# A change to a kernel

A Trainium2 kernel in raw Bass. Each change is traced through the code before it is run; then its result is given, and at the end why.

## The inputs

From the reference program:

~~~python
D_MODEL = 1024
BATCH = 1
SEQ = 512
DEPTH = 1
CHUNK = 64
EPS = 1e-6
D_RNN = 1024
RNN_BLOCKS = 8
RNN_BW = D_RNN // RNN_BLOCKS
CONV_W = 4
RG_C = 8.0
GLA_HEADS = 4
GLA_DK = 128
GLA_DV = 256
GLA_RANK = 16
GLA_TAU = 16.0
N_EXPERTS = 128
TOP_K = 8
D_EXPERT = 256
D_SHARED = 256
ROUTED_SCALE = 2.5
MOE_BLOCK = 64
IN_SPLITS = (D_RNN, D_RNN, GLA_HEADS * GLA_DK, GLA_HEADS * GLA_DK, GLA_HEADS * GLA_DV, GLA_HEADS * GLA_DV, GLA_RANK, D_MODEL, D_MODEL)
N_IN = 2 * D_RNN + 2 * GLA_HEADS * GLA_DK + 2 * GLA_HEADS * GLA_DV + GLA_RANK + 2 * D_MODEL
kernel_name = 'hybrid_rglru_gla_moe_adaln_encoder'
_drawn_inputs = setup_inputs
def setup_inputs(seed: int = 0) -> dict:
    key = jax.random.key(seed)
    ks = jax.random.split(key, 32)
    L, D = DEPTH, D_MODEL
    def nrm(k, shape, scale):
        return jax.random.normal(k, shape, jnp.float32) * scale
    def gain(k, shape):
        return 1.0 + 0.02 * jax.random.normal(k, shape, jnp.float32)
    a_pow = jax.random.uniform(ks[12], (L, D_RNN), jnp.float32, minval=0.9, maxval=0.999)
    a0 = a_pow ** (1.0 / RG_C)
    rg_lambda = jnp.log(a0) - jnp.log1p(-a0)
    return {
        'x': nrm(ks[0], (BATCH, SEQ, D), 1.0),
        'c': nrm(ks[1], (BATCH, D), 1.0),
        'ada_w': nrm(ks[2], (L, D, 6 * D), 0.5 * D ** -0.5),
        'ada_b': nrm(ks[3], (L, 6 * D), 0.02),
        'norm1_g': gain(ks[4], (L, D)),
        'w_in': nrm(ks[5], (L, D, N_IN), D ** -0.5),
        'conv_w': nrm(ks[6], (L, CONV_W, D_RNN), CONV_W ** -0.5),
        'conv_b': nrm(ks[7], (L, D_RNN), 0.02),
        'rg_wa': nrm(ks[8], (L, RNN_BLOCKS, RNN_BW, RNN_BW), RNN_BW ** -0.5),
        'rg_ba': nrm(ks[9], (L, D_RNN), 0.02),
        'rg_wx': nrm(ks[10], (L, RNN_BLOCKS, RNN_BW, RNN_BW), RNN_BW ** -0.5),
        'rg_bx': nrm(ks[11], (L, D_RNN), 0.02),
        'rg_lambda': rg_lambda,
        'gla_w_up': nrm(ks[13], (L, GLA_RANK, GLA_HEADS * GLA_DK), GLA_RANK ** -0.5),
        'gla_b_up': nrm(ks[14], (L, GLA_HEADS * GLA_DK), 0.02),
        'gla_norm_g': gain(ks[15], (L, GLA_HEADS, GLA_DV)),
        'w_branch_a': nrm(ks[16], (L, D_RNN, D), D_RNN ** -0.5),
        'w_branch_b': nrm(ks[17], (L, GLA_HEADS * GLA_DV, D), (GLA_HEADS * GLA_DV) ** -0.5),
        'w_out': nrm(ks[18], (L, D, D), D ** -0.5),
        'norm2_g': gain(ks[19], (L, D)),
        'router_w': nrm(ks[20], (L, D, N_EXPERTS), D ** -0.5),
        'router_b': nrm(ks[21], (L, N_EXPERTS), 0.01),
        'exp_w_gu': nrm(ks[22], (L, N_EXPERTS, D, 2 * D_EXPERT), D ** -0.5),
        'exp_w_down': nrm(ks[23], (L, N_EXPERTS, D_EXPERT, D), D_EXPERT ** -0.5),
        'shared_w_gu': nrm(ks[24], (L, D, 2 * D_SHARED), D ** -0.5),
        'shared_w_down': nrm(ks[25], (L, D_SHARED, D), D_SHARED ** -0.5),
        'final_g': gain(ks[26], (D,)),
    }
def setup_inputs(seed=0):
    import zlib
    import numpy as np
    out = dict(_drawn_inputs(seed))
    spreads = {}
    factors = {'norm1_g': 3.348,
     'rg_ba': 49.061,
     'rg_bx': 37.958,
     'gla_b_up': 7.915,
     'gla_norm_g': 22.325,
     'final_g': 7.63,
     'conv_b': 4.903,
     'norm2_g': 6.638,
     'router_b': 4.176}
    for name, (base, spread) in spreads.items():
        noise = np.random.default_rng([zlib.crc32(name.encode()), seed]).standard_normal(out[name].shape)
        drawn = base * np.exp(spread * noise) if base else spread * noise
        out[name] = __import__('jax').numpy.asarray(drawn.astype(out[name].dtype))
    for name, factor in factors.items():
        out[name] = (out[name] * factor).astype(out[name].dtype)
    return out
~~~

## The kernel

This version passes the check below. Parts that the changes do not touch are left out, as marked.

~~~python
from contextlib import ExitStack
import concourse.bass as bass
from concourse import mybir
ALU = mybir.AluOpType
ACT = mybir.ActivationFunctionType
F32 = mybir.dt.float32
BF16 = mybir.dt.bfloat16
U32 = mybir.dt.uint32
AX_X = mybir.AxisListType.X
P = 128
T = 512
TT = T // P
D = 1024
KT = D // P
NC = 512
CHUNK = 64
NCHUNK = T // CHUNK
HEADS = 4
DK = 128
DV = 256
RANK = 16
RNN_BLOCKS = 8
CONV_W = 4
RG_C = 8.0
EPS = 1e-6
E = 128
TOP_K = 8
DE = 256
MOE_BLOCKS = (T * TOP_K - E) // P + E
UNROLL, SPAN = 3, 6
SPANS = -(-MOE_BLOCKS // (UNROLL * SPAN))
TABLE = SPANS * SPAN * UNROLL + UNROLL
ROUTED_SCALE = 2.5
BANKS = 8
W_RX, W_RG, W_Q, W_K, W_V, W_OG, W_LR, W_GA, W_GB = 0, 1024, 2048, 2560, 3072, 4096, 5120, 5136, 6160
# ... lines 36 to 70 left out
def layer_program(nc, x, c, ada_w, ada_b, norm1_g, w_in, conv_w, conv_b, rg_wa, rg_ba, rg_wx, rg_bx,
# ... lines 72 to 74 left out
    J = {name: n for n, (name, _) in enumerate(jobs)}
    emptied_by = [engine for _, engine in jobs]
    emptied_n = [emptied_by[:n + 1].count(emptied_by[n]) for n in range(len(jobs))]
    with ExitStack() as ctx:
        def sb(name, shape, dt=F32, where=ctx):
            return where.enter_context(nc.sbuf_tensor(name, shape, dt))
        def sem(name):
            return ctx.enter_context(nc.semaphore(name))
        psum = ctx.enter_context(nc.psum_tensor("psum", [P, BANKS, NC], F32))
        u2_dram = nc.dram_tensor("u2_rows", (T, D), F32, kind="Internal").ap()
        sum_dram = nc.dram_tensor("expert_sum", (T + P, D), F32, kind="Internal").ap()
# ... lines 86 to 129 left out
        CW, CB, BA, BX, LAM, GN = 0, 32, 40, 48, 56, 64
        mix.close()
        moe = ExitStack()
        w_gu = sb("w_gu", [P, UNROLL, KT, 2 * DE], F32, moe)
        w_dn = sb("w_dn", [P, UNROLL, 2, D], F32, moe)
        u2T = sb("u2T", [P, KT, T], F32, moe)
        xg = sb("xg", [P, UNROLL, D], F32, moe)
        xT = sb("xT", [P, KT, P], F32, moe)
        y_rows = sb("y_rows", [P, D], F32, moe)
        router = sb("router", [P, KT, E], F32, moe)
# ... lines 140 to 156 left out
        got = sb("got", [P, 8], F32, moe)
        row_idx = sb("row_idx", [P, UNROLL, 1], U32, moe)
        order_of = mods[0:1, 4, 0:TABLE].bitcast(U32)
        fresh_of = mods[0:1, 5, 0:TABLE].bitcast(U32)
        add_idx = sb("add_idx", [P, UNROLL, 1], U32, moe)
        live_count = sb("live_count", [1, 1], U32, moe)
        row_w = sb("row_w", [P, UNROLL], F32, moe)
        gate_h = sel[:, 0:2].rearrange("p a n -> p (a n)")
        h_tok = sel[:, 2:4].rearrange("p a n -> p (a n)")
        hT = mask[:, 0:2]
        live_row = xT[0:1, 0:2].rearrange("p a n -> p (a n)")[:, 0:TABLE]
        expert_row = xT[0:1, 2:4].rearrange("p a n -> p (a n)")
        fresh_row = xT[0:1, 4:6].rearrange("p a n -> p (a n)")
        sgate = xT[:, 0:2].rearrange("p a n -> p (a n)")
        sum_tok = u2T[:, :, :].rearrange("p (t a) n -> p t (a n)", a=2)
        moe.close()
# ... lines 173 to 218 left out
        xg_zero = sem("xg_zero")
        w_loaded = [sem(f"w_loaded{s}") for s in range(UNROLL)]
        pick_ready = sem("pick_ready")
        idx_psum = sem("idx_psum")
        idx_ready = sem("idx_ready")
        gathered = [sem(f"gathered{s}") for s in range(UNROLL)]
        xT_psum = sem("xT_psum")
        xT_ready = sem("xT_ready")
        gu_done = sem("gu_done")
        silu_done = sem("silu_done")
        h_ready = sem("h_ready")
        hT_psum = sem("hT_psum")
        hT_ready = sem("hT_ready")
# ... lines 232 to 243 left out
        def bank(name):
            return psum[:, J[name] % BANKS, :]
        def wait_job(eng, name):
            eng.wait_ge(job_done, J[name] + 1)
        def wait_emptied(eng, name):
            n = J[name]
            eng.wait_ge(act_emptied if emptied_by[n] == "act" else dve_emptied, emptied_n[n])
        class Own:
            def __init__(self, eng, s):
                self.eng, self.s, self.n = eng, s, 0
            def __call__(self, ins):
                self.n += 1
                ins.then_inc(self.s, 1)
            def settle(self):
                self.eng.wait_ge(self.s, self.n)
        wl = w_in[0]
        k_major = lambda w: w.rearrange("(k p) n -> p k n", p=P)
        chunks = [(("ada", i), k_major(ada_w[0])[:, :, i * NC:(i + 1) * NC], ("ada", i)) for i in range(4)]
        chunks += [(("v", n), k_major(wl)[:, :, W_V + n * NC:W_V + (n + 1) * NC], ("v", n, TT - 1)) for n in range(2)]
        chunks += [("k", k_major(wl)[:, :, W_K:W_K + NC], ("k", TT - 1)),
                   ("q", k_major(wl)[:, :, W_Q:W_Q + NC], ("q", HEADS - 1))]
        for name, col in (("rg", W_RG), ("og", W_OG)):
            chunks += [((name, n), k_major(wl)[:, :, col + n * NC:col + (n + 1) * NC], (name, 4 * n + 3)) for n in range(2)]
        for n in range(2):
            chunks += [(("rx", n), k_major(wl)[:, :, W_RX + n * NC:W_RX + (n + 1) * NC], ("rx", 4 * n + 3))]
            chunks += [(("ada", i), k_major(ada_w[0])[:, :, i * NC:(i + 1) * NC], ("ada", i)) for i in range(4 + 4 * n, 8 + 4 * n)]
        for gate, y, col, w in (("gb", "yb", W_GB, w_branch_b), ("ga", "ya", W_GA, w_branch_a)):
            for n in range(2):
                chunks += [((gate, n), k_major(wl)[:, :, col + n * NC:col + (n + 1) * NC], (gate, 4 * n + 3)),
                           ((y, n), k_major(w[0])[:, :, n * NC:(n + 1) * NC], (y, 4 * n + 3))]
        chunks += [(("out", n), k_major(w_out[0])[:, :, n * NC:(n + 1) * NC], ("out", n, TT - 1)) for n in range(2)]
        chunks += [("sgu", k_major(shared_w_gu[0]), ("sgu", TT - 1))]
        chunks += [("sdown", shared_w_down[0].rearrange("(j p) n -> p j n", p=P), ("sdown", 1, TT - 1))]
        C = {name: n for n, (name, _, _) in enumerate(chunks)}
        def chunk(name):
            return ring[:, C[name] % 2]
        def wait_chunk(eng, name):
            eng.wait_ge(chunk_in[C[name] % 2], 16 * (C[name] // 2 + 1))
        sdown_w = ring[:, C["sdown"] % 2, 0:4].rearrange("p (j a) n -> p j (a n)", j=2)
        sh_tok = ring[:, C["sdown"] % 2, 4:6].rearrange("p a (t n) -> p (a t) n", n=DE)
        shT = ring[:, C["sdown"] % 2, 6:8]
        expert_gu = exp_w_gu[0].rearrange("e (p k) f -> e p k f", k=KT)
        expert_dn = exp_w_down[0].rearrange("e (j p) n -> e p j n", p=P)
        x_rows = x[0].rearrange("(t p) d -> p t d", p=P)
        SMALL = 7
        GU, HT, IDX, Y0 = 2, 3, 4, 5
        moe_bank = lambda n: psum[:, n, :]
        def live_blocks(eng, ask=True):
            with eng.Fori(0, SPANS) as span:
                live_span = eng.value_load(live_of[0:1, bass.ds(span * (SPAN * UNROLL), 1)], min_val=0, max_val=1)
                with eng.If(live_span > 0):
                    with eng.Fori(0, SPAN) as group:
                        i = span * SPAN + group
                        for s in range(UNROLL):
                            b = i * UNROLL + s
                            if not ask:
                                yield i, s, b
                                continue
                            live = eng.value_load(live_of[0:1, bass.ds(b, 1)], min_val=0, max_val=1)
                            with eng.If(live > 0):
                                yield i, s, b
                    eng.nop()
        block = ctx.enter_context(nc.Block())
        @block.sync
        def _(sp):
            for n, (name, src, _) in enumerate(chunks):
                if n >= 2:
                    wait_job(sp, chunks[n - 2][2])
                dst = sdown_w if name == "sdown" else ring[:, n % 2]
                sp.dma_start(dst, src).then_inc(chunk_in[n % 2], 16)
            wait_job(sp, ("out", 1, TT - 1))
            wait_emptied(sp, ("out", 1, TT - 1))
            sp.wait_ge(tables_ready, 1)
            def load_expert(b, s, done=None):
                live = sp.value_load(live_of[0:1, bass.ds(b, 1)], min_val=0, max_val=1)
                with sp.If(live > 0):
                    e = sp.value_load(expert_of[0:1, bass.ds(b, 1)], min_val=0, max_val=E - 1)
                    if done is not None:
                        sp.wait_ge(y_psum, done)
                    fresh = sp.value_load(fresh_of[0:1, bass.ds(b, 1)], min_val=0, max_val=1)
                    order = sp.value_load(order_of[0:1, bass.ds(b, 1)], min_val=0, max_val=E)
                    place = order % UNROLL
                    sp.dma_start(w_gu[:, bass.ds(place, 1)].rearrange("p o k f -> p (o k) f"), expert_gu[bass.ds(e, 1)].rearrange("o p k f -> p (o k) f"),
                                 cond=fresh > 0, bounds_check="skip_entire_dma").then_inc(w_loaded[s], 16)
                    sp.dma_start(w_dn[:, bass.ds(place, 1)].rearrange("p o j n -> p (o j) n"), expert_dn[bass.ds(e, 1)].rearrange("o p j n -> p (o j) n"),
                                 cond=fresh > 0, bounds_check="skip_entire_dma").then_inc(w_loaded[s], 16)
            for b in range(UNROLL):
                load_expert(b, b)
            for i, s, b in live_blocks(sp, ask=False):
                load_expert(b + UNROLL, s, 2 * b + 4)
            sp.wait_ge(experts_done, 1)
            sp.dma_start(sum_tok, sum_dram[0:T].rearrange("(t p) d -> p t d", p=P)).then_inc(sum_in, 16)
# ... lines 336 to 340 left out
        def _(pool):
            count = Own(pool, pool_own)
            def own(ins):
                count(ins)
                count.settle()
# ... lines 346 to 379 left out
            def step(n):
                if not isinstance(n, int) or n > 0:
                    pool.wait_ge(step_done, n)
                pool.tensor_tensor(step_word[:], ones[0:1, 0:1], ones[0:1, 0:1], ALU.mult).then_inc(step_done, 1)
            def gather(b, s, n):
                pool.wait_ge(idx_ready, b + 1)
                step(n)
                pool.indirect_dma_start(xg[:, s], None, u2_dram, bass.IndirectOffsetOnAxis(row_idx[:, s], 0),
                                        bounds_check=T - 1, oob_is_err=False).then_inc(gathered[s], 16)
            gather(0, 0, 0)
            gather(1, 1, 1)
            for i, s, b in live_blocks(pool):
                pool.wait_ge(xT_psum, 2 * b + 2)
                gather(b + 2, (s + 2) % UNROLL, 2 * b + 2)
                pool.wait_ge(scattered, 16 * b + 16)
                pool.wait_ge(y_ready, 2 * b + 4)
# ... lines 396 to 404 left out
        def _(act):
# ... lines 406 to 420 left out
            act.wait_ge(small_in, 16 * SMALL)
            act.activation(c_col[:], c_col[:], ACT.Silu).then_inc(c_ready, 1)
            act.wait_ge(x_in, 16)
            for t in range(TT):
# ... lines 425 to 479 left out
            for j in range(KT):
# ... lines 481 to 483 left out
                if j < 4:
                    wait_job(act, ("ss", HEADS - 1))
                act.activation(tmpT[:, j % 4], bank(("og", j)), ACT.Silu).then_inc(act_emptied, 1)
            for n in range(2):
                for q in range(4):
# ... lines 489 to 515 left out
            act.wait_ge(h_res, TT)
            act.dma_start(router[:], k_major(router_w[0])).then_inc(router_in, 16)
            act.dma_start(bias_row[:], router_b.broadcast_to([P, E])).then_inc(router_in, 16)
            for t in range(TT):
                act.wait_ge(h_res, TT + t + 1)
                act.activation(xT[:].rearrange("p k n -> p (k n)"), x_tok[:, t], ACT.Square, accum_out=stat[:, 4 + t:5 + t]).then_inc(sums2, 1)
                act.wait_ge(sums2, t + 1)
                act.activation(rstd[:, 4 + t:5 + t], stat[:, 4 + t:5 + t], ACT.Sqrt, bias=eps[:], scale=1.0 / D).then_inc(roots2, 1)
            for t in range(TT):
                act.wait_ge(u2_ready, t + 1)
                act.dma_start(u2_dram.rearrange("(t p) d -> p t d", p=P)[:, t], tmp_tok[:, t % 2]).then_inc(u2_out[t % 2], 16)
                for g in range(2):
                    wait_job(act, ("u2T", t, g))
                    act.activation(u2T[:, 4 * g:4 * g + 4, t * P:(t + 1) * P], bank(("u2T", t, g)).rearrange("p (k n) -> p k n", k=4), ACT.Copy).then_inc(act_emptied, 1)
            for t in range(TT):
                wait_job(act, ("router", t))
                act.activation(scores[:, t], bank(("router", t))[:, 0:E], ACT.Sigmoid).then_inc(act_emptied, 1)
            act.dma_start(row_a[:], final_g.rearrange("(o d) -> o d", o=1).broadcast_to([P, D])).then_inc(fg_in, 16)
            for t in range(TT):
                wait_job(act, ("sgu", t))
                if t:
                    wait_emptied(act, ("sgu", t - 1))
                act.activation(sgate, bank(("sgu", t))[:, 0:DE], ACT.Silu).then_inc(sgate_ready, 1)
            for t in range(TT):
                wait_job(act, ("shT", t))
                act.activation(shT[:, :, t * P:(t + 1) * P], bank(("shT", t))[:, 0:2 * P].rearrange("p (j n) -> p j n", j=2), ACT.Copy).then_inc(act_emptied, 1)
            for n in range(2):
                for t in range(TT):
                    wait_job(act, ("sdown", n, t))
                    act.activation(sum_tok[:, t, n * NC:(n + 1) * NC], bank(("sdown", n, t)), ACT.Copy).then_inc(act_emptied, 1)
            wait_emptied(act, ("sdown", 1, TT - 1))
            act.dma_start(sum_dram[0:T].rearrange("(t p) d -> p t d", p=P), sum_tok).then_inc(sum_started, 16)
            def turned_rows(n):
                for g in range(2):
                    act.wait_ge(xT_psum, 2 * n + 1 + g)
                    act.activation(xT[:, 4 * g:4 * g + 4], moe_bank(g).rearrange("p (k n) -> p k n", k=4), ACT.Copy).then_inc(xT_ready, 1)
            turned_rows(0)
            act.wait_ge(tables_ready, 1)
            act.nop().then_inc(y_ready, 2)
            for i, s, b in live_blocks(act):
                act.wait_ge(gu_done, b + 1)
                act.wait_ge(h_ready, b + 1)
                act.activation(gate_h, moe_bank(GU)[:, 0:DE], ACT.Silu).then_inc(silu_done, 1)
                turned_rows(b + 1)
                act.wait_ge(idx_ready, b + 1)
                act.wait_ge(scattered, 16 * b + 16)
                for g in range(2):
                    act.wait_ge(y_psum, 2 * b + 3 + g)
                    act.activation(y_rows[:, g * NC:(g + 1) * NC], moe_bank(Y0 + g), ACT.Copy, scale=row_w[:, s:s + 1]).then_inc(y_ready, 1)
            for t in range(TT):
                act.wait_ge(h2_res, t + 1)
                act.activation(xT[:].rearrange("p k n -> p (k n)"), x_tok[:, t], ACT.Square, accum_out=stat[:, t:t + 1]).then_inc(sums3, 1)
                act.wait_ge(sums3, t + 1)
                act.activation(rstd[:, t:t + 1], stat[:, t:t + 1], ACT.Sqrt, bias=eps[:], scale=1.0 / D).then_inc(roots3, 1)
        @block.vector
        def _(dve):
            own = Own(dve, dve_own)
            tt, ts, stt = dve.tensor_tensor, dve.tensor_scalar, dve.scalar_tensor_tensor
            wait_job(dve, "vectors")
            dve.tensor_copy(vec[:], bank("vectors")[:, 0:72]).then_inc(dve_emptied, 1)
            dve.wait_ge(small_in, 16 * SMALL)
            for n in range(4):
                wait_job(dve, ("ada", n))
                tt(sh1sc1[:, n], bank(("ada", n)), sh1sc1[:, n], ALU.add).then_inc(dve_emptied, 1)
            wait_emptied(dve, ("ada", 3))
            own(stt(row_a[:], sh1sc1[:, 2:4].rearrange("p a n -> p (a n)"), 1.0, row_a[:], ALU.add, ALU.mult))
            dve.wait_ge(roots1, 1)
            own(dve.reciprocal(rstd[:, 0:TT], rstd[:, 0:TT]))
            own.settle()
            for t in range(TT):
                if t >= 2:
                    wait_job(dve, ("uT", t - 2, 1))
                own(stt(tmp_tok[:, t % 2], x_tok[:, t], rstd[:, t:t + 1], row_a[:], ALU.mult, ALU.mult))
                own.settle()
                tt(tmp_tok[:, t % 2], tmp_tok[:, t % 2], sh1sc1[:, 0:2].rearrange("p a n -> p (a n)"), ALU.add).then_inc(u_ready, 1)
            dve.wait_ge(u_ready, TT)
            for t in range(TT):
                wait_job(dve, ("gate", t))
                dve.tensor_copy(la[:, t], bank(("gate", t))).then_inc(dve_emptied, 1)
            for t in range(TT):
                dve.wait_ge(log_ready, t + 1)
                stt(la[:, t], la[:, t], 0.0, er[:, t], ALU.min, ALU.subtract).then_inc(la_ready, 1)
            dve.wait_ge(sp_ready, 1)
# ... lines 599 to 601 left out
            for t in range(TT):
                wait_job(dve, ("k", t))
                wait_emptied(dve, ("rem", t))
                tt(er[:, t], bank(("k", t)), er[:, t], ALU.mult).then_inc(dve_emptied, 1)
            wait_emptied(dve, "tot")
            for n in range(NCHUNK):
# ... lines 608 to 622 left out
            for j in range(KT):
# ... lines 624 to 631 left out
                wait_emptied(dve, ("og", j))
                tt(oT[:, j], oT[:, j], tmpT[:, j % 4], ALU.mult).then_inc(og_used, 1)
            for n in range(2):
                for q in range(4):
# ... lines 636 to 646 left out
                for q in range(4):
                    j = 4 * n + q
                    wait_emptied(dve, ("ri", j))
                    tt(xr[:, q], xr[:, q], tmpT[:, q], ALU.mult).then_inc(ri_ready, 1)
                dve.wait_ge(ri_ready, 4 * n + 4)
                for q in range(4):
# ... lines 653 to 662 left out
                    own.settle()
                    own(tt(xr[:, q], xr[:, q], t2, ALU.mult))
                    own.settle()
                    own(dve.tensor_tensor_scan(t2, tau[:, q], xr[:, q], 0.0, ALU.mult, ALU.add))
                    own.settle()
                    tt(hgT[:, j], hgT[:, j], t2, ALU.mult).then_inc(rg_done, 1)
                for i in range(4 + 4 * n, 8 + 4 * n):
                    wait_job(dve, ("ada", i))
                    tt(mods[:, i - 4], bank(("ada", i)), mods[:, i - 4], ALU.add).then_inc(dve_emptied, 1)
            for j in range(KT):
                wait_emptied(dve, ("gb", j))
                wait_job(dve, ("yb", j))
                tt(mT[:, j], bank(("yb", j)), tmpT[:, j % 4], ALU.mult).then_inc(dve_emptied, 1)
            for j in range(KT):
                wait_emptied(dve, ("ga", j))
                wait_job(dve, ("ya", j))
                if j:
                    dve.wait_ge(m_ready, j)
                tt(t1, bank(("ya", j)), tmpT[:, j % 4], ALU.mult).then_inc(dve_emptied, 1)
                wait_emptied(dve, ("ya", j))
                tt(mT[:, j], mT[:, j], t1, ALU.add).then_inc(m_ready, 1)
            for n in range(2):
                for t in range(TT):
                    wait_job(dve, ("out", n, t))
                    if n or t:
                        dve.wait_ge(h_res, TT * n + t)
                    tt(t1, bank(("out", n, t)), mods[:, n], ALU.mult).then_inc(dve_emptied, 1)
                    wait_emptied(dve, ("out", n, t))
                    tt(x_tok[:, t, n * NC:(n + 1) * NC], x_tok[:, t, n * NC:(n + 1) * NC], t1, ALU.add).then_inc(h_res, 1)
            dve.wait_ge(n2_in, 16)
            own(stt(row_a[:], mods[:, 4:6].rearrange("p a n -> p (a n)"), 1.0, row_a[:], ALU.add, ALU.mult))
            own.settle()
            for t in range(TT):
# ... lines 696 to 702 left out
                own.settle()
                tt(tmp_tok[:, t % 2], tmp_tok[:, t % 2], mods[:, 2:4].rearrange("p a n -> p (a n)"), ALU.add).then_inc(u2_ready, 1)
            dve.wait_ge(router_in, 32)
            for t in range(TT):
                wait_emptied(dve, ("router", t))
                own(tt(sel[:, t], scores[:, t], bias_row[:], ALU.add))
                own.settle()
                own(dve.max(top8[:, t], sel[:, t]))
                own.settle()
                own(dve.match_replace(slot[:, t], top8[:, t], sel[:, t], -3e38))
                own.settle()
                own(tt(mask[:, t], slot[:, t], sel[:, t], ALU.not_equal))
                own.settle()
                dve.tensor_copy(mask_b[:, t], mask[:, t]).then_inc(mask_ready, 1)
                own(tt(w_left[:, t], scores[:, t], mask[:, t], ALU.mult))
                own.settle()
                own(dve.tensor_reduce(got[:, t:t + 1], w_left[:, t], AX_X, ALU.add))
# ... lines 720 to 724 left out
            for i in range(3):
                own(dve.tensor_copy(w3[:, :, :, i], w_left[:]))
                own.settle()
                if i < 2:
                    own(tt(w_left[:], w_left[:], w3[:, :, :, i], ALU.subtract))
                    own.settle()
            for t in range(TT):
                wait_job(dve, ("sgu", t))
                dve.wait_ge(sgate_ready, t + 1)
                tt(sh_tok[:, t], sgate, bank(("sgu", t))[:, DE:2 * DE], ALU.mult).then_inc(dve_emptied, 1)
            wait_job(dve, "count")
            dve.tensor_copy(n_col[:, 0:1], bank("count")[:, 0:1]).then_inc(dve_emptied, 1)
# ... lines 737 to 744 left out
            wait_job(dve, "bstart_col")
            tt(n_col[:, 3:4], bank("bstart_col")[:, 0:1], n_col[:, 1:2], ALU.add).then_inc(dve_emptied, 1)
            wait_emptied(dve, "bstart_col")
            own(ts(n_col[:, 3:4], n_col[:, 3:4], float(P), None, ALU.mult))
# ... lines 749 to 753 left out
            for t in range(TT):
                own(tt(slot[:, t], slot[:, t], sel[:, 0], ALU.add))
            own.settle()
            own(tt(slot[:], slot[:], mask[:], ALU.mult))
            own.settle()
            own(ts(slot[:], slot[:], -1.0, None, ALU.add))
# ... lines 760 to 762 left out
            own(dve.tensor_reduce(n_col[0:1, 2:3], live_row, AX_X, ALU.add))
            own.settle()
            own(dve.tensor_copy(live_count[:], n_col[0:1, 2:3]))
            own(ts(live_of[0:1, :], bank("table")[0:1, 0:TABLE], float(E), None, ALU.is_lt))
            ts(expert_row[:, 0:TABLE], bank("table")[0:1, 0:TABLE], float(E - 1), None, ALU.min).then_inc(dve_emptied, 1)
            wait_emptied(dve, "table")
            own(dve.tensor_copy(expert_of, expert_row[:, 0:TABLE]))
            own(dve.memset(fresh_row[:, 0:1], 1.0))
            own(tt(fresh_row[:, 1:TABLE], expert_row[:, 1:TABLE], expert_row[:, 0:TABLE - 1], ALU.not_equal))
            own.settle()
            own(dve.tensor_copy(fresh_of, fresh_row[:, 0:TABLE]))
            own(dve.tensor_tensor_scan(live_row, fresh_row[:, 0:TABLE], fresh_row[:, 0:TABLE], -1.0, ALU.add, ALU.bypass))
            own.settle()
            own(dve.tensor_copy(order_of, live_row))
            dve.wait_ge(xg_zero, 2)
            own(dve.tensor_copy(pick_cols[:, :, 0:2], tok_cols[:]))
            own.settle()
            dve.nop().then_inc(tables_ready, 1)
            def pick_rows(n):
                e = dve.value_load(expert_of[0:1, bass.ds(n, 1)], min_val=0, max_val=E - 1)
                if not isinstance(n, int) or n:
                    dve.wait_ge(idx_psum, n)
                for t in range(TT):
                    own_loop = ts(pick[:, t], iota_row[:], block_start[:, bass.ds(n, 1)], slot[:, t, bass.ds(e, 1)], ALU.add, ALU.is_equal)
                    own_loop.then_inc(pick_ready, 1)
                dve.tensor_copy(pick_cols[:, :, 2:5], w3[:, :, bass.ds(e, 1), :].rearrange("p t o w -> p t (o w)")).then_inc(pick_ready, 1)
            def find_rows(n, s):
                dve.wait_ge(idx_psum, n + 1)
                dve.tensor_copy(got[:, 0:5], moe_bank(IDX)[:, 0:5]).then_inc(found, 1)
                dve.wait_ge(found, 4 * n + 1)
                stt(got[:, 5:6], got[:, 0:1], -1.0, got[:, 1:2], ALU.add, ALU.add).then_inc(found, 1)
                dve.wait_ge(found, 4 * n + 2)
                stt(got[:, 6:7], got[:, 5:6], 0.0, dummy_row[:], ALU.is_lt, ALU.mult).then_inc(found, 1)
                stt(row_w[:, s:s + 1], got[:, 2:3], got[:, 3:4], got[:, 4:5], ALU.add, ALU.add).then_inc(found, 1)
                dve.wait_ge(found, 4 * n + 4)
                tt(row_idx[:, s], got[:, 5:6], got[:, 6:7], ALU.add).then_inc(idx_ready, 1)
            dve.nop().then_inc(h_ready, 1)
            for n in range(2):
                pick_rows(n)
                find_rows(n, n)
            for i, s, b in live_blocks(dve):
                dve.wait_ge(silu_done, b + 1)
                dve.wait_ge(hT_psum, b + 1)
                tt(h_tok, gate_h, moe_bank(GU)[:, DE:2 * DE], ALU.mult).then_inc(h_ready, 1)
                pick_rows(b + 2)
                dve.wait_ge(hT_psum, b + 2)
                dve.wait_ge(y_psum, 2 * b + 2)
                dve.tensor_copy(hT, moe_bank(HT)[:, 0:2 * P].rearrange("p (j n) -> p j n", j=2)).then_inc(hT_ready, 1)
                dve.wait_ge(y_ready, 2 * b + 2)
                dve.tensor_copy(add_idx[:, s], row_idx[:, s]).then_inc(add_ready, 1)
                find_rows(b + 2, (s + 2) % UNROLL)
            dve.wait_ge(sum_in, 16)
            for t in range(TT):
                own2 = tt(sum_tok[:, t], sum_tok[:, t], g2_row, ALU.mult)
                own(own2)
                own.settle()
                tt(x_tok[:, t], x_tok[:, t], sum_tok[:, t], ALU.add).then_inc(h2_res, 1)
            dve.wait_ge(fg_in, 16)
            for t in range(TT):
                dve.wait_ge(roots3, t + 1)
                own(dve.reciprocal(rstd[:, t:t + 1], rstd[:, t:t + 1]))
                own.settle()
                stt(x_tok[:, t], x_tok[:, t], rstd[:, t:t + 1], row_a[:], ALU.mult, ALU.mult).then_inc(out_ready, 1)
        @block.tensor
        def _(pe):
            def start_job(name):
                n = J[name]
                if n >= BANKS:
                    wait_emptied(pe, jobs[n - BANKS][0])
            def end_job(ins):
                ins.then_inc(job_done, 1)
            def product(name, lhs, rhs, dst=None, tiles=KT):
                start_job(name)
                dst = bank(name) if dst is None else dst
                for k in range(tiles):
                    mm = pe.matmul(dst, lhs(k), rhs(k), start=(k == 0), stop=(k == tiles - 1))
                end_job(mm)
            def turn(name, src, tiles):
                start_job(name)
                for i, k in enumerate(tiles):
                    mm = pe.transpose(bank(name)[:, i * P:(i + 1) * P], src(k), ident[:])
                end_job(mm)
            def feature_major(name, j, weights, acts):
                product(name, lambda k: weights[:, k, (j % 4) * P:(j % 4 + 1) * P], lambda k: acts[:, k])
            def token_major(name, t, weights, acts, tiles=KT):
                product(name, lambda k: acts[:, k, t * P:(t + 1) * P], lambda k: weights[:, k], tiles=tiles)
            pe.wait_ge(consts_ready, 1)
            pe.wait_ge(rows_in, 16 * 6)
            start_job("vectors")
            end_job(pe.transpose(bank("vectors")[:, 0:72], vec_rows, ident[0:72, 0:72]))
            pe.wait_ge(c_rep_ready, 1)
            def ada(i):
                wait_chunk(pe, ("ada", i))
                product(("ada", i), lambda k: c_rep[:, k], lambda k: chunk(("ada", i))[:, k])
# ... lines 857 to 865 left out
            for t in range(TT):
                product(("gate", t), lambda k: lrT[0:RANK + 1, t * P:(t + 1) * P], lambda k: wup[0:RANK + 1, :], tiles=1)
            for n in range(2):
                wait_chunk(pe, ("v", n))
                for t in range(TT):
                    token_major(("v", n, t), t, chunk(("v", n)), uT)
            for t in range(TT):
                pe.wait_ge(la_ready, t + 1)
                product(("rem", t), lambda k: later[:], lambda k: la[:, t], tiles=1)
            start_job("tot")
            for h in range(HEADS):
                for t in range(TT):
                    at = h * NCHUNK + 2 * t
                    mm = pe.matmul(bank("tot")[:, at:at + 2], la[:, t, h * DK:(h + 1) * DK], in_chunk[:], start=True, stop=True)
            end_job(mm)
            wait_chunk(pe, "k")
            for t in range(TT):
# ... lines 883 to 886 left out
            for n in range(NCHUNK + 1):
                if n < NCHUNK:
                    t, lo = n // 2, (n % 2) * CHUNK
                    wait_emptied(pe, ("k", t))
                    for g in range(2):
                        start_job(("kv", n, g))
                        for h in range(2 * g, 2 * g + 2):
                            mm = pe.matmul(bank(("kv", n, g))[:, (h % 2) * DV:(h % 2 + 1) * DV], er[lo:lo + CHUNK, t, h * DK:(h + 1) * DK],
                                           v_tok[lo:lo + CHUNK, t, h * DV:(h + 1) * DV], start=True, stop=True)
                        end_job(mm)
                if n >= 1:
                    m = n - 1
# ... lines 899 to 901 left out
                    for j in range(KT):
                        mm = pe.matmul(bank(("o", m))[:, j * CHUNK:(j + 1) * CHUNK], state[:, m % 2, j // 2, (j % 2) * P:(j % 2 + 1) * P],
                                       qT[:, j // 2, m * CHUNK:(m + 1) * CHUNK], start=True, stop=True)
                    end_job(mm)
            for j in range(KT):
                if j % 4 == 0:
                    wait_chunk(pe, ("rg", j // 4))
                feature_major(("rg", j), j, chunk(("rg", j // 4)), uT)
            for h in range(HEADS):
                pe.wait_ge(sq_ready, h + 1)
                product(("ss", h), lambda k: ones[:], lambda k: tmpT[:, 2 * (h % 2) + k], tiles=2)
            for j in range(KT):
                if j % 4 == 0:
# ... lines 915 to 917 left out
            for n in range(2):
# ... lines 919 to 921 left out
                for j in range(4 * n, 4 * n + 4):
                    wait_emptied(pe, ("rx", j))
                    for i, name in enumerate(("ra", "ri")):
                        product((name, j), lambda k: gate_w[:, i, j], lambda k: xr[:, j % 4], tiles=1)
                for i in range(4 + 4 * n, 8 + 4 * n):
                    ada(i)
# ... lines 928 to 942 left out
                for t in range(TT):
                    token_major(("out", n, t), t, chunk(("out", n)), mT)
            for t in range(TT):
                pe.wait_ge(u2_ready, t + 1)
                for g in range(2):
                    turn(("u2T", t, g), lambda k: tmp_tok[:, t % 2, k * P:(k + 1) * P], range(4 * g, 4 * g + 4))
            pe.wait_ge(router_in, 32)
            for t in range(TT):
                wait_emptied(pe, ("u2T", t, 1))
                product(("router", t), lambda k: u2T[:, k, t * P:(t + 1) * P], lambda k: router[:, k], dst=bank(("router", t))[:, 0:E])
            wait_chunk(pe, "sgu")
            for t in range(TT):
                token_major(("sgu", t), t, chunk("sgu"), u2T)
            pe.wait_ge(mask_ready, TT)
            product("count", lambda t: mask_b[:, t], lambda t: ones_b[:, 0:1], dst=bank("count")[:, 0:1], tiles=TT)
            start_job("pos")
            for t in range(TT):
                for i in range(t + 1):
                    mm = pe.matmul(bank("pos")[:, t * E:(t + 1) * E], tri[:] if i == t else ones_b[:], mask_b[:, i], start=(i == 0), stop=(i == t))
            end_job(mm)
            pe.wait_ge(nb_ready, 1)
            product("bstart_col", lambda k: tri[:], lambda k: nb_rep[:, 0:1], dst=bank("bstart_col")[:, 0:1], tiles=1)
            product("bstart_row", lambda k: nb_rep[:], lambda k: tri[:], dst=bank("bstart_row")[:, 0:E], tiles=1)
            pe.wait_ge(over_ready, 1)
            product("table", lambda k: ones_b[:, 0:1], lambda k: over[:], dst=bank("table")[0:1, 0:TABLE], tiles=1)
            for t in range(TT):
                wait_emptied(pe, ("sgu", t))
                turn(("shT", t), lambda k: sh_tok[:, t, k * P:(k + 1) * P], range(2))
            wait_chunk(pe, "sdown")
            wait_emptied(pe, ("shT", TT - 1))
            for n in range(2):
                for t in range(TT):
                    product(("sdown", n, t), lambda k: shT[:, k, t * P:(t + 1) * P], lambda k: sdown_w[:, k, n * NC:(n + 1) * NC], tiles=2)
            def find(n):
                pe.wait_ge(pick_ready, 5 * n + 5)
                if not isinstance(n, int) or n:
                    pe.wait_ge(idx_ready, n)
                for t in range(TT):
                    mm = pe.matmul(moe_bank(IDX)[:, 0:5], pick[:, t], pick_cols[:, t], start=(t == 0), stop=(t == TT - 1))
                mm.then_inc(idx_psum, 1)
            def turn_rows(n, s, uses):
                pe.wait_ge(gathered[s], uses)
                for k in range(KT):
                    mm = pe.transpose(moe_bank(k // 4)[:, (k % 4) * P:(k % 4 + 1) * P], xg[:, s, bass.ds(k, P, KT)], ident[:])
                    if k % 4 == 3:
                        mm.then_inc(xT_psum, 1)
            pe.wait_ge(act_emptied, emptied_by.count("act"))
            pe.wait_ge(dve_emptied, emptied_by.count("dve"))
            pe.wait_ge(tables_ready, 1)
            pe.nop().then_inc(hT_psum, 1)
            pe.nop().then_inc(y_psum, 2)
            find(0)
            find(1)
            turn_rows(0, 0, 16)
            for i, s, b in live_blocks(pe):
                order = pe.value_load(order_of[0:1, bass.ds(b, 1)], min_val=0, max_val=E)
                place = bass.ds(order % UNROLL, 1)
                pe.wait_ge(w_loaded[s], 32 * i + 32)
                pe.wait_ge(xT_ready, 2 * b + 2)
                for k in range(KT):
                    mm = pe.matmul(moe_bank(GU), xT[:, k], w_gu[:, place, k].rearrange("p o n -> p (o n)"), start=(k == 0), stop=(k == KT - 1))
                mm.then_inc(gu_done, 1)
                turn_rows(b + 1, (s + 1) % UNROLL, 16 * i + 16 + 16 * ((s + 1) // UNROLL))
                pe.wait_ge(h_ready, b + 2)
                for j in range(2):
                    mm = pe.transpose(moe_bank(HT)[:, j * P:(j + 1) * P], h_tok[:, j * P:(j + 1) * P], ident[:])
                mm.then_inc(hT_psum, 1)
                find(b + 2)
                pe.wait_ge(hT_ready, b + 1)
                pe.wait_ge(y_ready, 2 * b + 2)
                for g in range(2):
                    for j in range(2):
                        mm = pe.matmul(moe_bank(Y0 + g), hT[:, j], w_dn[:, place, j, g * NC:(g + 1) * NC].rearrange("p o n -> p (o n)"), start=(j == 0), stop=(j == 1))
                    mm.then_inc(y_psum, 1)
_INS = ["x", "c", "ada_w", "ada_b", "norm1_g", "w_in", "conv_w", "conv_b", "rg_wa", "rg_ba", "rg_wx", "rg_bx",
        "rg_lambda", "gla_w_up", "gla_b_up", "gla_norm_g", "w_branch_a", "w_branch_b", "w_out", "norm2_g",
        "router_w", "router_b", "exp_w_gu", "exp_w_down", "shared_w_gu", "shared_w_down", "final_g"]
def kernel(**inputs):
    import numpy as _np
    import concourse.bacc as _bacc
    from concourse import mybir as _mybir
    from concourse.bass_utils import run_bass_kernel_spmd as _run
    nc = _bacc.Bacc("TRN2", target_bir_lowering=False, num_devices=1)
    arrays, args = {}, []
    for name in _INS:
        a = _np.ascontiguousarray(inputs[name])
        arrays[f"in_{name}"] = a
        args.append(nc.dram_tensor(f"in_{name}", a.shape, _mybir.dt.from_np(a.dtype), kind="ExternalInput").ap())
    result = nc.dram_tensor("result", (1, T, D), _mybir.dt.float32, kind="ExternalOutput").ap()
    layer_program(nc, *args, result)
    r = _run(nc, [arrays], core_ids=[0])
    return r.results[0]["result"]
~~~

## The check

Each version is built for the chip and then run in the instruction-level simulator with its race detector on. The run must end, and the outputs must be finite and agree with the reference within bounds. A version can fail by a data race, a semaphore race, a deadlock, NaN or inf, wrong values, a read of memory that it has not written, or a refusal by the build. The simulator fills memory that was never written with NaN and refuses most reads of bytes that still belong to an earlier tile. The race detector takes semaphore waits and drains, with what follows from them, as order. Queue order serves between TensorE's matmuls and transposes, except in the row-tile case below; on another engine it does not order a compute instruction's write after an earlier compute instruction's read, whatever the distance. It also counts as data races, when nothing orders them, two engines on one PSUM bank and 32-partition quadrant, reads included; two matmuls from different row tiles of one tiling mode into one bank and quadrant; and two Pool instructions in which different Q7 cores both read or both write the same 16 partitions, the cores being counted from each operand's start partition. A wait on an engine's compute instruction covers its earlier compute instructions. Most reads of SBUF or PSUM bytes last written under another tensor's name are refused, padding included.

## Change 1, to the kernel above

~~~diff
--- before.py
+++ after.py
@@ -553,7 +553,7 @@
             act.wait_ge(tables_ready, 1)
             act.nop().then_inc(y_ready, 2)
             for i, s, b in live_blocks(act):
-                act.wait_ge(gu_done, b + 1)
+                act.wait_ge(gu_done, 2 * b + 1)
                 act.wait_ge(h_ready, b + 1)
                 act.activation(gate_h, moe_bank(GU)[:, 0:DE], ACT.Silu).then_inc(silu_done, 1)
                 turned_rows(b + 1)
@@ -800,17 +800,19 @@
             for n in range(2):
                 pick_rows(n)
                 find_rows(n, n)
+            pick_rows(2)
             for i, s, b in live_blocks(dve):
                 dve.wait_ge(silu_done, b + 1)
+                dve.wait_ge(gu_done, 2 * b + 2)
                 dve.wait_ge(hT_psum, b + 1)
                 tt(h_tok, gate_h, moe_bank(GU)[:, DE:2 * DE], ALU.mult).then_inc(h_ready, 1)
-                pick_rows(b + 2)
                 dve.wait_ge(hT_psum, b + 2)
                 dve.wait_ge(y_psum, 2 * b + 2)
                 dve.tensor_copy(hT, moe_bank(HT)[:, 0:2 * P].rearrange("p (j n) -> p j n", j=2)).then_inc(hT_ready, 1)
                 dve.wait_ge(y_ready, 2 * b + 2)
                 dve.tensor_copy(add_idx[:, s], row_idx[:, s]).then_inc(add_ready, 1)
                 find_rows(b + 2, (s + 2) % UNROLL)
+                pick_rows(b + 3)
             dve.wait_ge(sum_in, 16)
             for t in range(TT):
                 own2 = tt(sum_tok[:, t], sum_tok[:, t], g2_row, ALU.mult)
@@ -999,9 +1001,11 @@
                 place = bass.ds(order % UNROLL, 1)
                 pe.wait_ge(w_loaded[s], 32 * i + 32)
                 pe.wait_ge(xT_ready, 2 * b + 2)
-                for k in range(KT):
-                    mm = pe.matmul(moe_bank(GU), xT[:, k], w_gu[:, place, k].rearrange("p o n -> p (o n)"), start=(k == 0), stop=(k == KT - 1))
-                mm.then_inc(gu_done, 1)
+                for g in range(2):
+                    for k in range(KT):
+                        mm = pe.matmul(moe_bank(GU)[:, g * DE:(g + 1) * DE], xT[:, k],
+                                       w_gu[:, place, k, g * DE:(g + 1) * DE].rearrange("p o n -> p (o n)"), start=(k == 0), stop=(k == KT - 1))
+                    mm.then_inc(gu_done, 1)
                 turn_rows(b + 1, (s + 1) % UNROLL, 16 * i + 16 + 16 * ((s + 1) // UNROLL))
                 pe.wait_ge(h_ready, b + 2)
                 for j in range(2):
~~~

### Trace

1. The hunks.
- Hunk 1, ScalarE loop: the wait before the Silu changes from `gu_done >= b + 1` to `gu_done >= 2 * b + 1`. It touches `moe_bank(GU)` (bank 2) and `gate_h`.
- Hunk 2, VectorE: `pick_rows(2)` is added before the loop. `dve.wait_ge(gu_done, 2 * b + 2)` is added before the `tt` into `h_tok`. `pick_rows(b + 2)` is removed and `pick_rows(b + 3)` is placed after `find_rows(b + 2, ...)`. It touches `pick`, `pick_cols`, `pick_ready`, `idx_psum`, `expert_of` and `block_start`.
- Hunk 3, TensorE loop: one group of 8 matmuls with 512 columns becomes two groups g = 0, 1 of 8 matmuls with 256 columns, into bank 2 columns `g * DE:(g + 1) * DE`. Each group increments `gu_done`.

2. Counts of `gu_done`. Block b raises it to 2b+1 after g = 0 and to 2b+2 after g = 1.
- b = 0: ScalarE waits for 1, VectorE for 2.
- b = 5: waits for 11 and 12.
- Last live block L: waits for 2L+1 and 2L+2, both produced in TensorE's trip L.

Every value is reachable, so these waits cannot hang. Whether another engine waits on `gu_done` in the left-out lines 396 to 404 cannot be told from the printed code; it is not relied on.

3. Operands of the split matmul. The output is `[128, 256]` fp32, 1 KiB, at byte 0 or byte 1024 of bank 2. The moving operand `w_gu[:, place, k, 0:256]` or `[..., 256:512]` is a contiguous run after `"p o n -> p (o n)"` with o = 1. It is written by the `w_loaded[s]` DMAs that TensorE already waits on. TensorE reads SBUF and writes fp32 to PSUM, which is legal.

4. Does the second `start=True` spoil the first half? The Trainium skill, "PSUM — Partial Sum Buffer", states that the first matmul of a group clears the written-bits of the whole bank on the quadrants written, but not the data. It also states that matmuls start and complete in program order. Group g = 0 ends at k = 7 before g = 1 begins at k = 0, so the two groups are never open together. Columns 0:256 keep their finished sums, and the next write to them is the next block's `start=(k == 0)`. The values are intact.

5. ScalarE's read of bank 2 against group g = 1. The lines on ScalarE, trip b = 0:
- `act.wait_ge(gu_done, 1)`, met when the eighth matmul of g = 0 completes.
- `act.wait_ge(h_ready, 1)`, met by `dve.nop().then_inc(h_ready, 1)` before VectorE's loop.
- `act.activation(gate_h, moe_bank(GU)[:, 0:DE], ACT.Silu)`, a read of bank 2 on all 128 partitions.

On TensorE, the instruction after `mm.then_inc(gu_done, 1)` for g = 0 is `pe.matmul(moe_bank(GU)[:, 256:512], ...)`, with no wait in between. It writes bank 2 on 128 partitions, since `xT[:, k]` has 128 columns.

Does anything order the eight g = 1 writes before the Silu? The value 1 of `gu_done` covers only g = 0 and earlier TensorE work. `h_ready >= 1` comes from VectorE after `tables_ready` and before any expert matmul.

Does anything order the Silu before the g = 1 writes? TensorE's waits in this trip ahead of them are `w_loaded[s]` and `xT_ready >= 2`. The latter comes from `turned_rows(0)`, which precedes the Silu on ScalarE. TensorE never waits on `silu_done`.

So the ScalarE read and the TensorE writes are unordered, on bank 2, quadrants 0 to 3, in disjoint columns. The check counts two engines on one bank and quadrant as a data race. The same skill page states that a different address in the same bank and quadrant still collides. In the passing version the single increment followed the last write to the bank, which closed this pair.

6. Later trips of the same pair. At b = 5 ScalarE waits `gu_done >= 11` and `h_ready >= 6`; the sixth `h_ready` increment is the `tt` of block 4, which follows only `gu_done >= 10`. The writes that lead to 12 remain unordered with the Silu. The pair recurs in every live block, and block 0 is live because 512 × 8 assignments exist.

7. VectorE's read of bank 2. `tt(h_tok, gate_h, moe_bank(GU)[:, DE:2 * DE], ...)` follows `silu_done >= b + 1` and `gu_done >= 2 * b + 2`, so it comes after both ScalarE's read and all sixteen matmuls. The next block's matmuls follow `pe.wait_ge(h_ready, b + 2)` in trip b, which covers this `tt`. This access is closed on both sides.

8. The moved `pick_rows`, write after read on `pick` and `pick_cols`. `pick_rows(n)` waits `idx_psum >= n`, meaning `find(n - 1)` has finished reading them.
- `pick_rows(2)` waits for 2, which `find(1)` gives before TensorE's loop; `find_rows(1, 1)` has already waited for it.
- `pick_rows(b + 3)` waits for b+3, given by `find(b + 2)` in TensorE's trip b.

The earlier VectorE writes of `pick` are covered through `find`'s wait on `pick_ready`. No overwrite precedes its reader.

9. Counts of `pick_ready`. Each call adds 5. After calls 0, 1, 2 the count is 15, and `find(2)` in trip 0 waits `5 * 2 + 5 = 15`. In trip 1, `find(3)` waits for 20, given by `pick_rows(3)` at the end of VectorE's trip 0. That call needs `idx_psum >= 3` from TensorE's trip 0. `find(3)` also needs `idx_ready >= 3` from `find_rows(2, ...)` in the same VectorE trip. No cycle forms. After trip L one call, `pick_rows(L + 3)`, has no consumer, and its 5 increments are waited on by nobody.

10. Index range of `b + 3`. `MOE_BLOCKS = (4096 - 128) // 128 + 128 = 159`, `SPANS = ceil(159 / 18) = 9`, `TABLE = 162 + 3 = 165`. The largest b is 161, so `bass.ds(n, 1)` reaches 164, the last column of `expert_of`, which `tensor_copy(expert_of, expert_row[:, 0:TABLE])` wrote. SyncE already uses `b + UNROLL` on that table. The width and writer of `block_start` are in left-out lines.

11. The tail. The last `pick_rows` is followed on VectorE by `tt(sum_tok...)`. `sum_tok` aliases `u2T`, and nothing printed places `pick` there. The removed `pick_rows(b + 2)` took its `idx_psum >= b + 2` wait with it; `find_rows(b + 2, ...)` still waits for b+3, so nothing that follows loses cover.

12. Weighing. The counts are consistent, the accumulation is sound and the moved `pick_rows` calls are ordered. The one fault is step 5: the Silu reads bank 2 after only half of the matmuls, while group g = 1 writes the same bank and quadrants with no semaphore between them. It is present on every schedule from block 0. The unseen width of `block_start` is a remote possibility of an earlier refusal. The forecast is failure by a data race, a PSUM bank conflict between ScalarE and TensorE.

Verdict before the run: it fails with a data race (chance of passing: 3 in 100).

### Result

The version failed with a data race.

~~~text
PsumBankConflict: PSUM bank conflict (core 0): Activation READ(psum) and the earlier PE WRITE(psum) both use PSUM bank 2, partitions 0-31, and nothing orders them: the earlier instruction is PE instruction #1090 and engine Activation is only synchronized with PE instructions through #1082.
Prior Instruction I-4462 :  PE Matmult out=[dt.float32@psum_set+1280:[[4096, 128], [1, 256]]] in=[dt.float32@w_gu_set:R[PE_tmp_4460][[12288, 128], [1, 256]], dt.float32@xT_set+896:[[1024, 128], [1, 128]]] start_tensor_calc=False stop_tensor_calc=True tile_size=(128, 128) tile_position=(0, 0)  update:S[gu_done]++1
Current Instruction I-1517 : ACT Activation wait:S[h_ready]>=R[Activation_tmp_1514] out=[dt.float32@sel_set:[[512, 128], [1, 256]]] in=[dt.float32@psum_set+1024:[[4096, 128], [1, 256]], 0, 1, 0] func=ActivationFunctionType.Silu  update:S[silu_done]++1
~~~

## Trying a fix

Step 5 found this fault: the Silu reads bank 2 (`psum_set+1024`), synchronized with PE through #1082, while PE #1090 writes `psum_set+1280` unordered. A repair must separate the halves by bank to keep the early Silu; bank 7 is unused by the printed expert loop.

~~~diff
--- before.py
+++ after.py
@@ -287,5 +287,5 @@
         x_rows = x[0].rearrange("(t p) d -> p t d", p=P)
         SMALL = 7
-        GU, HT, IDX, Y0 = 2, 3, 4, 5
+        GU, HT, IDX, Y0, UP = 2, 3, 4, 5, 7
         moe_bank = lambda n: psum[:, n, :]
         def live_blocks(eng, ask=True):
@@ -806,5 +806,5 @@
                 dve.wait_ge(gu_done, 2 * b + 2)
                 dve.wait_ge(hT_psum, b + 1)
-                tt(h_tok, gate_h, moe_bank(GU)[:, DE:2 * DE], ALU.mult).then_inc(h_ready, 1)
+                tt(h_tok, gate_h, moe_bank(UP)[:, 0:DE], ALU.mult).then_inc(h_ready, 1)
                 dve.wait_ge(hT_psum, b + 2)
                 dve.wait_ge(y_psum, 2 * b + 2)
@@ -1004,5 +1004,5 @@
                 for g in range(2):
                     for k in range(KT):
-                        mm = pe.matmul(moe_bank(GU)[:, g * DE:(g + 1) * DE], xT[:, k],
+                        mm = pe.matmul(moe_bank((GU, UP)[g])[:, 0:DE], xT[:, k],
                                        w_gu[:, place, k, g * DE:(g + 1) * DE].rearrange("p o n -> p (o n)"), start=(k == 0), stop=(k == KT - 1))
                     mm.then_inc(gu_done, 1)
~~~

Group g = 0 fills bank 2 and g = 1 fills bank 7, so the early Silu shares no bank with running matmuls. TensorE waits for all earlier jobs to be emptied before the loop, and `h_ready >= b + 2` protects both banks from the next block. Counts stay the same. The remaining risks are a left-out user of bank 7 and the unseen width of `block_start`; both look small, so a pass is expected. Chance of passing: 90 in 100.

The patched version passed the check.

The run confirms that separate banks remove the conflict while the early Silu and the moved `pick_rows` calls stay. The patch cures the fault and adds no wait; it gives up no overlap and spends bank 7, which the printed expert loop left free. Separate banks were not the only possible repair: a TensorE wait for `silu_done >= b + 1` before group g = 1 would also order the pair and keep the Silu ahead of those matmuls, but the two could then not overlap (not run). Neither the `pick_rows` hunk nor the split was tested alone, and the patched version was not run on a chip.

## Why change 1 failed

The deciding rule is the check's: two engines on one PSUM bank and quadrant need order, whatever the columns. The Trainium skill, "PSUM — Partial Sum Buffer", agrees: disjoint columns still raise a collision error, and colliding readers mostly get wrong data. A chip would be harmed whenever the accesses overlap (not run). Before the change, the single `mm.then_inc(gu_done, 1)` followed the last write to the bank and protected the Silu.

The trace in hindsight. Step 5 decided it, and steps 4 and 7 hold beside it. Steps 2 and 10 left open lines that are not printed: other waits on `gu_done`, and the width of `block_start` under index b + 3, at most 164. The failing run reached the expert loop, so the build accepted the index. The patched version keeps `pick_rows(2)`, `pick_rows(b + 3)` and the doubled `gu_done` counts, and its pass agrees with steps 2, 8, 9 and 10 in the simulator. The trace named no second fault, and the run showed none.

To carry over. When one matmul group is split into column halves so that another engine can start reading after the first half, check whether the second half still writes the PSUM bank and quadrant being read. The reader's wait must cover every write to that bank and quadrant that is not ordered after the read, or the halves need separate banks.
